# A change to a kernel

A Trainium2 kernel in Tile. Each change is traced through the code before it is run; then its result is given, and at the end why.

## The inputs

From the reference program:

~~~python
D_MODEL = 1024
BATCH = 1
SEQ = 1024
DEPTH = 1
DEC_BATCH = 8
DEC_SEQ = 16
PAST_LEN = 512
CHUNK = 64
EPS = 1e-6
A_CHUNK = 128
A_GROUPS = 8
A_WIDTH = D_MODEL
A_GDIM = A_WIDTH // A_GROUPS
B_HEADS = 4
B_DK = 256
B_DV = 512
B_QK = B_HEADS * B_DK
B_V = B_HEADS * B_DV
ROPE_BASE = 10000.0
SPLITS = (A_WIDTH, 2 * A_WIDTH, 2 * A_WIDTH + B_QK, 2 * A_WIDTH + 2 * B_QK,
          2 * A_WIDTH + 2 * B_QK + B_V, 2 * A_WIDTH + 2 * B_QK + 2 * B_V)
IN_COLS = 2 * A_WIDTH + 2 * B_QK + 2 * B_V + 2 * D_MODEL
P_HEADS = 8
P_NKEYS = 128
P_EXPERTS = P_NKEYS * P_NKEYS
P_DKEY = 256
P_HALF = P_DKEY // 2
P_TOPK = 16
P_BLOCK = 256
kernel_name = "hybrid_sgu_retention_peer_stream_step"
_drawn_inputs = setup_inputs
def setup_inputs(seed: int = 0) -> dict:
    key = jax.random.key(seed)
    ks = jax.random.split(key, 21)
    f = jnp.float32
    nrm = lambda k, shape, scale: jax.random.normal(k, shape, f) * scale
    return {
        "x_prompt": nrm(ks[0], (BATCH, SEQ, D_MODEL), 1.0),
        "x_sample": nrm(ks[1], (DEC_BATCH, DEC_SEQ, D_MODEL), 1.0),
        "state_ret": nrm(ks[2], (DEPTH, DEC_BATCH, B_HEADS, B_DK, B_DV), 0.1),
        "w_in": nrm(ks[3], (DEPTH, D_MODEL, IN_COLS), D_MODEL ** -0.5),
        "w_s": nrm(ks[4], (DEPTH, A_GROUPS, A_CHUNK, A_CHUNK), A_CHUNK ** -0.5),
        "b_s": 1.0 + nrm(ks[5], (DEPTH, A_GROUPS, A_CHUNK), 0.02),
        "g_sgu": 1.0 + nrm(ks[6], (DEPTH, A_WIDTH), 0.02),
        "w_proj_a": nrm(ks[7], (DEPTH, A_WIDTH, D_MODEL), A_WIDTH ** -0.5),
        "w_proj_b": nrm(ks[8], (DEPTH, B_V, D_MODEL), B_V ** -0.5),
        "b_gate": nrm(ks[9], (DEPTH, 2 * D_MODEL), 0.01),
        "w_out": nrm(ks[10], (DEPTH, D_MODEL, D_MODEL), D_MODEL ** -0.5),
        "g_mix": 1.0 + nrm(ks[11], (DEPTH, D_MODEL), 0.02),
        "g_ffn": 1.0 + nrm(ks[12], (DEPTH, D_MODEL), 0.02),
        "w_query": nrm(ks[13], (DEPTH, D_MODEL, P_HEADS * P_DKEY), D_MODEL ** -0.5),
        "sub_keys_1": nrm(ks[14], (DEPTH, P_NKEYS, P_HALF), P_HALF ** -0.5),
        "sub_keys_2": nrm(ks[15], (DEPTH, P_NKEYS, P_HALF), P_HALF ** -0.5),
        "expert_u": nrm(ks[16], (DEPTH, P_EXPERTS, D_MODEL), D_MODEL ** -0.5),
        "expert_v": nrm(ks[17], (DEPTH, P_EXPERTS, D_MODEL), D_MODEL ** -0.5),
        "g_final": 1.0 + nrm(ks[18], (D_MODEL,), 0.02),
    }
def setup_inputs(seed=0):
    import zlib
    import numpy as np
    out = dict(_drawn_inputs(seed))
    spreads = {}
    factors = {'b_s': 8.0,
     'g_sgu': 2.759,
     'b_gate': 8.0,
     'g_ffn': 8.0,
     'w_query': 4.169,
     'sub_keys_1': 4.204,
     'sub_keys_2': 4.248,
     'expert_u': 4.605,
     'expert_v': 4.128,
     'g_final': 2.899}
    for name, (base, spread) in spreads.items():
        noise = np.random.default_rng([zlib.crc32(name.encode()), seed]).standard_normal(out[name].shape)
        drawn = base * np.exp(spread * noise) if base else spread * noise
        out[name] = __import__('jax').numpy.asarray(drawn.astype(out[name].dtype))
    for name, factor in factors.items():
        out[name] = (out[name] * factor).astype(out[name].dtype)
    return out
~~~

## The kernel

This version passes the check below. Parts that the changes do not touch are left out, as marked.

~~~python
from contextlib import ExitStack
import concourse.bass as bass
import concourse.tile as tile
from concourse import mybir
from concourse._compat import with_exitstack
F32 = mybir.dt.float32
F32R = mybir.dt.float32r
BF16 = mybir.dt.bfloat16
I32 = mybir.dt.int32
U32 = mybir.dt.uint32
AF = mybir.ActivationFunctionType
OP = mybir.AluOpType
AX = mybir.AxisListType
P = 128
D = 1024
KD = D // P
NTILE = 9
HEADS, DK, DV = 4, 256, 512
PH, NKEYS, TOPK = 8, 128, 16
HK = PH * TOPK
NB, LS = 8, 16
PAST = 512
EPS = 1e-6
GAMMA = [1.0 - 2.0 ** (-5.0 - h) for h in range(HEADS)]
U_IN, U_PA, U_PB, U_OUT, U_Q, N_UNITS = 0, 80, 88, 104, 112, 128
C_GMIX, C_GSGU, C_BG, C_SK1, C_SK2 = 0, 8, 16, 32, 160
N_VEC = 288
K_KDP, K_EPP, K_DMP, K_TRI, K_IOTA, K_ID = 0, 4, 8, 520, 648, 776
N_CST = 904
S_KDS, S_EPS, S_DMS, S_TRS = 0, 32, 36, 548
N_SMP = 676
GROUPS = [[0], [1, 2, 3, 4], [5, 6, 7, 8]]
JOBS = [("g", 0), ("p", 1), ("g", 2), ("p", 3), ("g", 4), ("p", 7), ("p", 8), ("g", 5), ("g", 6)]
DENSE = [t for kind, t in JOBS if kind == "p"]
TD = len(DENSE) * P
LT = 16
BE = 4
@with_exitstack
def step_kernel(ctx: ExitStack, tc: tile.TileContext, x, state, wall, wst, bs, rows, vec, cst, smp, cosd, sind, euv,
                eud, evd,
                y_p, y_s, st_p, st_s, sgu_s):
    nc = tc.nc
    ctx.enter_context(tc.manual_schedule())
    const = ctx.enter_context(tc.tile_pool(name="const", bufs=1))
    dr = ctx.enter_context(tc.tile_pool(name="dr", bufs=1, space=bass.MemoryType.DRAM))
    peer = ctx.enter_context(tc.tile_pool(name="peer", bufs=1))
    wp = ctx.enter_context(tc.tile_pool(name="wp", bufs=2))
    trunk_sb, trunk_ps = ExitStack(), ExitStack()
    act = trunk_sb.enter_context(tc.tile_pool(name="act", bufs=1))
    gp = trunk_ps.enter_context(tc.tile_pool(name="gp", bufs=2, space=bass.MemoryType.PSUM))
    sp = trunk_ps.enter_context(tc.tile_pool(name="sp", bufs=4, space=bass.MemoryType.PSUM))
    mm, tr = nc.tensor.matmul, nc.tensor.transpose
    cs = const.tile([P, N_CST], F32, name="cs")
    nc.sync.dma_start(cs, cst)
    vc = const.tile([P, N_VEC], F32, name="vc")
    nc.sync.dma_start(vc, vec)
    ident = cs[:, K_ID:K_ID + P]
    sk = [vc[:, C_SK1:C_SK1 + P], vc[:, C_SK2:C_SK2 + P]]
    hb = const.tile([P, 16], F32, name="hb")
    nc.vector.tensor_scalar(hb, vc[:, C_BG:C_BG + 16], 0.5, None, op0=OP.mult)
    epst = const.tile([P, 1], F32, name="epst")
    nc.vector.memset(epst, EPS)
    gfin = const.tile([P, D], F32, name="gfin")
    nc.sync.dma_start(gfin, row_bcast(rows, 2))
    xsp, tsp, ssp = [], [], []
    for i in range(NTILE):
        xsp.append(dr.tile([P, D], F32, name=f"xsp{i}"))
        tsp.append(dr.tile([P, D], F32, name=f"tsp{i}"))
        ssp.append(dr.tile([P, PH, 2 * P], F32, name=f"ssp{i}"))
    pdr = dr.tile([TD // LT, P, NKEYS * LT], F32, name="pdr")
    iota = const.tile([P, TOPK], BF16, name="iota")
    nc.vector.tensor_copy(iota, cs[:, K_IOTA:K_IOTA + TOPK])
    stsp = [dr.tile([P, 2, DV], F32, name=f"stsp{h}") for h in range(HEADS)]
    order = []
    for g in range(len(GROUPS)):
        for h in range(HEADS):
            for b in (8 + h, 12 + h, 16 + 2 * h, 17 + 2 * h, 24 + 2 * h, 25 + 2 * h):
                order += [U_IN + 2 * b, U_IN + 2 * b + 1]
# ... lines 79 to 86 left out
        order += [U_OUT + i for i in range(8)] + [U_Q + i for i in range(16)]
    per = len(order) // len(GROUPS)
    whole = lambda n: len(GROUPS[n // per]) == 1
    NRAW, NPART, NBK = 2, 3, 3
    wst_ = {"take": 0, "load": 0, "split": 0}
    raws, parts = {}, {}
    def load(n):
        u, whole_tag = order[n], ("wraw", "whi", "wlo")[n % 3]
        t = wp.tile([P, 4, 256], F32, name="wraw", **({"tag": whole_tag} if whole(n) else {}),
                    bufs=NPART if whole(n) and n % 3 else NRAW)
        nc.sync.dma_start(t, wall[u])
        return t
    def take():
        n = wst_["take"]
        wst_["take"] += 1
        while wst_["split"] < min(n + 2, len(order)):
# ... lines 103 to 110 left out
            else:
                hi = wp.tile([P, 4, 256], F32R, name="whi", bufs=NPART)
                lo = wp.tile([P, 4, 256], F32R, name="wlo", bufs=NPART)
# ... lines 114 to 118 left out
    def products(w, a):
        return [(w[0], a[0])] if len(a) == 1 else [(w[0], a[0]), (w[1], a[0]), (w[0], a[1])]
    late = []
    def store(out, src, after=2):
        late.append([after, out, src])
    def flush(all_=False):
        for e in late:
            e[0] -= 1
        while late and (all_ or late[0][0] <= 0):
            _, out, src = late.pop(0)
            nc.sync.dma_start(out, src)
    def mm_us(n, parts=3):
        return n / 2400.0 * (4 if parts == 1 else 1)
    def gemm_f(acts, T, base, nk=2):
        ps = gp.tile([P, 2, 512], F32, name="gps")
# ... lines 134 to 144 left out
    def gemm_t(acts, nt, base):
        ps = gp.tile([P, 4, 256], F32, name="gps")
# ... lines 147 to 157 left out
        return ps[:, :nt]
    def split(parts, src, scale=None):
        if scale is None:
            nc.scalar.copy(parts[0], src)
        else:
            nc.scalar.activation(parts[0], src, AF.Copy, scale=scale)
        if len(parts) == 1:
            return
        if scale is None:
            nc.vector.tensor_tensor(parts[1], src, parts[0].bitcast(F32), op=OP.subtract)
        else:
            nc.vector.scalar_tensor_tensor(parts[1], src, scale, parts[0].bitcast(F32), op0=OP.mult, op1=OP.subtract)
    def sumsq(src, dst):
        junk = gp.tile([P, D], F32, name="gps")
        nc.scalar.activation(junk, src, AF.Square, accum_out=dst)
    def rstd_of(r, ssq, n, bias):
        nc.scalar.activation(r, ssq, AF.Sqrt, scale=1.0 / n, bias=bias)
        nc.vector.reciprocal(r, r)
    def pair_tiles(pool, T, tag, k=KD):
        return [pool.tile([P, k, T], F32R if T > P else F32, name=f"{tag}{j}", tag=f"{tag}{j}")
                for j in range(2 if T > P else 1)]
    def trunk(gi):
        tl = GROUPS[gi]
        nt = len(tl)
        T = nt * P
        sample = tl[0] == 0
        hT = pair_tiles(act, T, "h")
        with tc.tile_pool(name="p0", bufs=1) as pl:
            xt = pl.tile([P, nt, D], F32, name="xt")
            ss = pl.tile([P, 4], F32, name="ss")
# ... lines 188 to 193 left out
            for k in range(KD):
                ps = sp.tile([P, 512], F32, name="sps")
# ... lines 196 to 199 left out
        with tc.tile_pool(name="pm", bufs=1) as pm:
            pb = pm.tile([P, KD, T], F32, name="pb")
            with tc.tile_pool(name="p1", bufs=1) as pl:
                yield from retention(pl, tl, nt, T, sample, hT, pb)
            with tc.tile_pool(name="p2", bufs=1) as pl:
# ... lines 205 to 208 left out
        with tc.tile_pool(name="p3", bufs=1) as py:
            tT = pair_tiles(py, T, "y")
            with tc.tile_pool(name="p4", bufs=1) as pl:
                yield from project(pl, tl, nt, T, mT, tT)
                flush(True)
            with tc.tile_pool(name="p5", bufs=1) as pl:
                yield from query(pl, tl, nt, T, tT)
                flush(True)
    def retention(pl, tl, nt, T, sample, hT, pb):
        cosT = pl.tile([P, T], F32, name="cosT")
        sinT = pl.tile([P, T], F32, name="sinT")
        nc.sync.dma_start(cosT, cosd[:, tl[0] * P:tl[0] * P + T])
        nc.sync.dma_start(sinT, sind[:, tl[0] * P:tl[0] * P + T])
        cos2 = cosT[:, None, :].to_broadcast([P, 2, T])
        sin2 = sinT[:, None, :].to_broadcast([P, 2, T])
        if sample:
            cm = pl.tile([P, S_TRS], F32, name="cm")
            nc.sync.dma_start(cm, smp[:, :S_TRS])
            qm = pl.tile([P, 2, NB, 2 * LS], F32, name="qm")
            nc.vector.memset(qm, 0.0)
        def rotary(ps, name):
            a = pl.tile([P, 2, T], F32, name=name)
            b = pl.tile([P, 2, T], F32, name="rot", tag="sg")
            nc.vector.tensor_tensor(a, ps, cos2, op=OP.mult)
            nc.vector.tensor_tensor(b, ps, sin2, op=OP.mult)
            nc.vector.tensor_tensor(a[:, 0], a[:, 0], b[:, 1], op=OP.subtract)
            nc.vector.tensor_tensor(a[:, 1], a[:, 1], b[:, 0], op=OP.add)
            return a
        def finish(o):
            ybT = pair_tiles(pl, T, "y", 4)
            for i in range(nt):
                ps = sp.tile([P, 4, P], F32, name="sps")
                for k in range(4):
                    tr(ps[:, k], o[:, i, k * P:(k + 1) * P], ident)
                split([t[:, :, i * P:(i + 1) * P] for t in ybT], ps)
            return ybT
        def merge_b(ybT, h):
            for cb in range(4):
                dst = pb[:, 2 * cb:2 * cb + 2]
                if h == HEADS - 1:
                    th = pl.tile([P, 2, T], F32, name="th", tag="sg")
# ... lines 250 to 261 left out
        for h in range(HEADS):
# ... lines 263 to 267 left out
            v = pl.tile([P, nt, DV], F32, name="v")
# ... lines 269 to 271 left out
            sc = pl.tile([P, nt, P], F32, name="sc")
            kt = pl.tile([P, nt, 256], F32, name="kt")
            for i, t in enumerate(tl):
                cols = slice(i * P, (i + 1) * P)
                ps = sp.tile([P, 512], F32, name="sps")
# ... lines 277 to 282 left out
                if t == 0:
                    nc.scalar.copy(kt[:, i], ps[:, P:3 * P])
                    for c in range(2):
                        qv = q[:, c, cols].rearrange("p (b a l) -> p b a l", a=2, l=LS)
                        dv = qm[:, c].rearrange("p (b a) m -> p b a m", a=2)
                        for a in range(2):
                            nc.vector.tensor_copy(dv[:, :, a, a * LS:(a + 1) * LS], qv[:, :, a])
                else:
                    nc.scalar.activation(kt[:, i], ps[:, P:3 * P], AF.Copy, scale=cs[:, K_KDP + h:K_KDP + h + 1])
                yield 0.6
            ss = pl.tile([P, 4], F32, name="ss", bufs=2)
            S = None
            if tl[0] > 1:
                S = pl.tile([P, 2, DV], F32, name="S")
                nc.sync.dma_start(S, stsp[h])
            for i, t in enumerate(tl):
                cols = slice(i * P, (i + 1) * P)
                po = sp.tile([P, DV], F32, name="sps")
                if t == 0:
                    mm(po, sc[:, i], v[:, i], start=True, stop=False)
                    for b in range(NB):
                        c0 = S_KDS + h * NB + b
                        for c in range(2):
                            Sb = pl.tile([P, DV], F32, name="Sb", bufs=6)
                            nc.sync.dma_start(Sb, state[b, h, c * P:(c + 1) * P])
                            kb = pl.tile([P, P], F32, name="kb", bufs=2)
                            nc.scalar.activation(kb, kt[:, i, c * P:(c + 1) * P], AF.Copy, scale=cm[:, c0:c0 + 1])
                            pu = sp.tile([P, DV], F32, name="sps")
                            mm(pu, kb, v[:, i], start=True, stop=True)
                            r = 2 * LS * (b // 2)
                            mm(po[r:r + 2 * LS], qm[:, c, b], Sb, start=False, stop=b % 2 == 1 and c == 1)
                            nc.vector.scalar_tensor_tensor(Sb, Sb, GAMMA[h] ** LS, pu, op0=OP.mult, op1=OP.add)
                            store(st_s[b, h, c * P:(c + 1) * P], Sb, 1)
                        yield 3.5
                else:
                    mm(po, sc[:, i], v[:, i], start=True, stop=S is None)
                    pus = []
                    for c in range(2):
                        pu = sp.tile([P, DV], F32, name="sps")
                        mm(pu, kt[:, i, c * P:(c + 1) * P], v[:, i], start=True, stop=True)
                        pus.append(pu)
                    if S is not None:
                        for c in range(2):
                            mm(po, q[:, c, cols], S[:, c], start=False, stop=c == 1)
                        for c in range(2):
                            nc.vector.scalar_tensor_tensor(S[:, c], S[:, c], GAMMA[h] ** P, pus[c],
                                                           op0=OP.mult, op1=OP.add)
                    else:
                        S = pl.tile([P, 2, DV], F32, name="S")
# ... lines 332 to 340 left out
            rr = pl.tile([P, 4], F32, name="rr", bufs=2)
            ep, e = (cm, S_EPS + h) if sample else (cs, K_EPP + h)
            rstd_of(rr[:, :nt], ss[:, :nt], DV, ep[:, e:e + 1])
            for j in range(2):
                ps = yield from gemm_t(hT, nt, U_IN + 2 * (24 + 2 * h + j))
                sg = pl.tile([P, nt, 256], F32, name="sg", tag="sg")
# ... lines 347 to 354 left out
    def gating(pl, tl, nt, T, sample, hT, pb):
        va = pl.tile([P, nt, D], F32, name="va")
        wsb = {}
        if sample:
            trs = pl.tile([P, P], F32, name="trs")
            nc.sync.dma_start(trs, smp[:, S_TRS:S_TRS + P])
            w16 = pl.tile([P, 8, LS], F32, name="w16")
            for n in range(NB):
                nc.sync.dma_start(w16[n * LS:(n + 1) * LS], wst[:, :LS, :LS].rearrange("g m n -> m g n"))
        def prefetch_ws(g):
            if g < 8:
                bsb = pl.tile([P, P], F32, name="bsb", bufs=2)
                nc.sync.dma_start(bsb, row_bcast(bs, slice(g, g + 1)))
                ws = pl.tile([P, P], F32, name="ws", bufs=2)
                if sample:
                    r16 = lambda a: a.rearrange("p (b l) -> p b l", l=LS)
                    nc.vector.tensor_tensor(r16(ws), r16(trs), w16[:, g, None, :].to_broadcast([P, NB, LS]), op=OP.mult)
                else:
                    nc.sync.dma_start(ws, wst[g])
                    nc.vector.tensor_tensor(ws, ws, cs[:, K_TRI:K_TRI + P], op=OP.mult)
                wsb[g] = ws, bsb
# ... lines 376 to 380 left out
        ss = pl.tile([P, 4], F32, name="ss")
# ... lines 382 to 385 left out
        if sample:
            for j in range(2):
                cols = slice(j * 512, (j + 1) * 512)
                grow = pl.tile([P, 512], F32, name="grow", bufs=2)
# ... lines 390 to 393 left out
        for b in range(4):
            ups = yield from gemm_f(hT, T, U_IN + 2 * b)
            for c in range(2):
                g = 2 * b + c
                uT = pl.tile([P, T], F32, name="uT", bufs=2)
# ... lines 399 to 401 left out
                ps = sp.tile([P, 512], F32, name="sps")
                for i, t in enumerate(tl):
                    mm(ps[:, i * P:(i + 1) * P], va[:, i, g * P:(g + 1) * P], ws, start=True, stop=True)
                yt = pl.tile([P, T], F32, name="yt")
# ... lines 406 to 413 left out
        for cb in range(4):
            ps = yield from gemm_f(hT, T, U_IN + 2 * (32 + cb))
            th = []
            for c in range(2):
                j = 2 * cb + c
                th.append(pl.tile([P, T], F32, name="th", tag="uT", bufs=2))
# ... lines 420 to 425 left out
    def project(pl, tl, nt, T, mT, tT):
        grow = pl.tile([P, D], F32, name="grow")
        nc.sync.dma_start(grow, row_bcast(rows, 1))
        x1 = pl.tile([P, nt, D], F32, name="x1")
# ... lines 430 to 435 left out
        ss = pl.tile([P, 4], F32, name="ss")
        for i, t in enumerate(tl):
            sumsq(x1[:, i], ss[:, i:i + 1])
            rstd_of(ss[:, i:i + 1], ss[:, i:i + 1], D, epst)
            tt = pl.tile([P, D], F32, name="tt", bufs=2)
            nc.vector.scalar_tensor_tensor(tt, x1[:, i], ss[:, i:i + 1], grow, op0=OP.mult, op1=OP.mult)
            store(xsp[t], x1[:, i])
            store(tsp[t], tt, 1)
            for j in range(2):
                ps = sp.tile([P, 4, P], F32, name="sps")
# ... lines 446 to 449 left out
    def query(pl, tl, nt, T, tT):
        def scores(h, qh):
            for i, t in enumerate(tl):
                ps = sp.tile([P, 2, P], F32, name="sps")
                for c in range(2):
                    mm(ps[:, c], qh[:, c, i * P:(i + 1) * P], sk[c], start=True, stop=True)
                st = pl.tile([P, 2, P], F32, name="st", bufs=2 * nt)
                nc.scalar.copy(st, ps)
                store(ssp[t][:, h], st.rearrange("p a b -> p (a b)"), 1)
        prev = None
        for h in range(PH):
            qh = pl.tile([P, 2, T], F32, name="qh", bufs=2)
            nc.scalar.copy(qh, (yield from gemm_f(tT, T, U_Q + 2 * h)))
            if prev:
                scores(*prev)
# ... lines 465 to 468 left out
    GB, AHEAD, LAG = 4, 2, 1
    PACE = [4.2]
    ready = set()
    T_ = {}
    def topk_units(kind, t):
        d = T_[t] = {}
        if kind == "g":
            d["x"] = peer.tile([P, D], F32, name="tx", bufs=2)
            nc.sync.dma_start(d["x"], tsp[t])
            d["acc"] = peer.tile([P, D], F32, name="acc", bufs=2)
            nc.sync.dma_start(d["acc"], xsp[t])
            d["idx"] = peer.tile([P, HK], I32, name="idx", bufs=2)
            d["s"] = peer.tile([P, HK], F32, name="sdot", bufs=2)
        d["w"] = peer.tile([P, HK], F32, name="w", bufs=2)
        v12 = peer.tile([P, 2, PH, TOPK], F32, name="v12")
        i12 = peer.tile([P, 2, PH, TOPK], BF16, name="i12")
        tmp = peer.tile([P, P], F32, name="ktmp")
        sc = {}
        def load_s(h):
            if h < PH:
                sc[h] = peer.tile([P, 2 * P], F32, name="s12", bufs=2)
                nc.sync.dma_start(sc[h], ssp[t][:, h])
        def top16(src, tmp, v, ix):
            nc.vector.max(v[:, :8], src)
            nc.vector.max_index(ix[:, :8], v[:, :8], src)
            nc.vector.match_replace(tmp, v[:, :8], src, -3.0e38)
            nc.vector.max(v[:, 8:], tmp)
            nc.vector.max_index(ix[:, 8:], v[:, 8:], tmp)
        load_s(0)
        load_s(1)
        for h in range(PH):
            iu = peer.tile([P, 2, TOPK], U32, name="iu")
            for c in range(2):
                top16(sc[h][:, c * P:(c + 1) * P], tmp, v12[:, c, h], iu[:, c])
            nc.vector.tensor_copy(i12[:, :, h], iu)
            load_s(h + 2)
            yield 2.5
        cand = peer.tile([P, PH, 64], F32, name="cand", tag="oh")
        lo = 0
        for i0, i1, nj in ((0, 1, 16), (1, 4, 8), (4, 8, 4), (8, 16, 1)):
            ni = i1 - i0
            nc.vector.tensor_tensor(cand[:, :, lo:lo + ni * nj].rearrange("p h (i j) -> p h i j", j=nj),
                                    v12[:, 0, :, i0:i1, None].to_broadcast([P, PH, ni, nj]),
                                    v12[:, 1, :, None, :nj].to_broadcast([P, PH, ni, nj]), op=OP.add)
            lo += ni * nj
        vals = peer.tile([P, PH, TOPK], F32, name="vals")
        pos = peer.tile([P, PH, TOPK], U32, name="pos")
        for h in range(PH):
            top16(cand[:, h], tmp[:, :64], vals[:, h], pos[:, h])
# ... lines 518 to 521 left out
        pf, fi = (peer.tile([P, HK], F32, name=n) for n in ("pf", "fi"))
        sh = peer.tile([P, HK], U32, name="sh")
        ij = peer.tile([P, 2, HK], BF16, name="ij")
        ts, stt, tt = nc.vector.tensor_scalar, nc.vector.scalar_tensor_tensor, nc.vector.tensor_tensor
        nc.vector.tensor_copy(pf, pos)
        ts(sh, pos, 3, None, op0=OP.logical_shift_right)
        ts(fi, sh, -1.0, 0.0, op0=OP.add, op1=OP.max)
        ts(sh, pos, 2, None, op0=OP.logical_shift_right)
        stt(fi, sh, -6.0, fi, op0=OP.add, op1=OP.max)
        stt(fi, pf, -48.0, fi, op0=OP.add, op1=OP.max)
        nc.vector.tensor_copy(ij[:, 0], fi)
        tt(pf, pf, fi, op=OP.subtract)
        m = peer.tile([P, HK], F32, name="m", tag="sh")
        for lim, mul, out in ((8.0, 3.0, pf), (4.0, 4.0, pf), (1.0, 8.0, ij[:, 1])):
            ts(m, fi, lim, mul, op0=OP.min, op1=OP.mult)
            tt(out, pf, m, op=OP.subtract)
        yield 2.0
        e = d["e"] = peer.tile([P, 2, HK], F32, name="e12")
        for c in range(2):
            for q in range(2):
                n, hh = HK // 2, PH // 2
                hs = slice(q * n, (q + 1) * n)
                oh = peer.tile([P, n, TOPK], BF16, name="oh")
# ... lines 545 to 550 left out
        if kind == "g":
            stt(m, e[:, 0], float(NKEYS), e[:, 1], op0=OP.mult, op1=OP.add)
            nc.vector.tensor_copy(d["idx"], m)
        w3 = d["w"].rearrange("p (h k) -> p h k", k=TOPK)
        sm = peer.tile([P, PH], F32, name="sm")
        tt(w3, vals, vals[:, :, 0:1].to_broadcast([P, PH, TOPK]), op=OP.subtract)
        nc.scalar.activation(d["w"], d["w"], AF.Exp)
        nc.vector.tensor_reduce(sm, w3, axis=AX.X, op=OP.add)
        nc.vector.reciprocal(sm, sm)
        tt(w3, w3, sm[:, :, None].to_broadcast([P, PH, TOPK]), op=OP.mult)
        yield 1.0
    queue = []
    def dots(t, j, b):
        d = T_[t]
        nc.vector.tensor_tensor_reduce(out=b[:, :D], in0=b[:, :D], in1=d["x"], op0=OP.mult, op1=OP.add,
                                       scale=1.0, scalar=0.0, accum_out=d["s"][:, j:j + 1])
        nc.scalar.activation(d["s"][:, j:j + 1], d["s"][:, j:j + 1], AF.Gelu_apprx_tanh)
        nc.scalar.activation(d["s"][:, j:j + 1], d["s"][:, j:j + 1], AF.Copy, scale=d["w"][:, j:j + 1])
    def gathered(n_left):
        if len(queue) > AHEAD and queue[AHEAD] is not None:
            dots(*queue[AHEAD])
        if len(queue) > AHEAD + LAG:
            last = queue.pop()
            if last is not None:
                t, j, b = last
                d = T_[t]
                nc.vector.scalar_tensor_tensor(d["acc"], b[:, D:], d["s"][:, j:j + 1], d["acc"], op0=OP.mult, op1=OP.add)
                if j == HK - 1:
                    out_norm(d["acc"], d["x"], t)
                    del T_[t]
    def gather(t):
        d = T_[t]
        for j in range(HK):
            b = peer.tile([P, 2 * D], F32, name="gat", bufs=GB)
            nc.gpsimd.indirect_dma_start(out=b, out_offset=None, in_=euv,
                                         in_offset=bass.IndirectOffsetOnAxis(ap=d["idx"][:, j:j + 1], axis=0))
            queue.insert(0, (t, j, b))
            gathered(1)
            yield PACE[0]
    def drain():
        for _ in range(AHEAD + LAG + 1):
            queue.insert(0, None)
            gathered(0)
        queue.clear()
    def expand(t):
        d = T_.pop(t)
        ps = sp.tile([P, 3, P], F32, name="sps")
        tr(ps[:, 0], d["e"][:, 0], ident)
        tr(ps[:, 1], d["e"][:, 1], ident)
        tr(ps[:, 2], d["w"], ident)
        eT = peer.tile([P, 3, P], F32, name="eT")
        nc.scalar.copy(eT, ps)
        io = cs[:, K_IOTA:K_IOTA + P]
        st = None
        def products(c, ab):
            nonlocal st
            if c % 2 == 0:
                st = peer.tile([P, NKEYS, LT], F32, name="gat", bufs=GB)
            for q in range(2):
                ps = sp.tile([P, 4, P], F32, name="sps")
                for j in range(4):
                    mm(ps[:, j], ab[:, 0, 4 * q + j], ab[:, 1, 4 * q + j], start=True, stop=True)
                k = 8 * (c % 2) + 4 * q
                nc.scalar.copy(st[:, :, k:k + 4].rearrange("p e t -> p t e"), ps)
            if c % 2:
                nc.gpsimd.dma_start(pdr[DENSE.index(t) * (P // LT) + c // 2], st.rearrange("p e t -> p (e t)"))
        last = None
        for c in range(2 * P // LT):
            ab = peer.tile([P, 2, 8, P], F32, name="gat", bufs=GB)
            nc.vector.tensor_tensor(ab[:, 1], eT[:, 1, 8 * c:8 * c + 8, None].to_broadcast([P, 8, P]),
                                    io[:, None, :].to_broadcast([P, 8, P]), op=OP.is_equal)
            for j in range(8):
                k = 8 * c + j
                nc.vector.tensor_scalar(ab[:, 0, j], io, eT[:, 0, k:k + 1], eT[:, 2, k:k + 1],
                                        op0=OP.is_equal, op1=OP.mult)
            if last:
                products(*last)
            last = c, ab
            yield 4.0
        products(*last)
    def out_norm(acc, junk, t):
        r = peer.tile([P, 1], F32, name="rfin")
        nc.scalar.activation(junk, acc, AF.Square, accum_out=r)
        rstd_of(r, r, D, epst)
        nc.vector.scalar_tensor_tensor(acc, acc, r, gfin, op0=OP.mult, op1=OP.mult)
        nc.sync.dma_start(y_s if t == 0 else y_p[t - 1], acc)
    expanded = set()
    def jobs():
        pre = None
        for n, (kind, t) in enumerate(JOBS):
            if pre is None:
                while t not in ready:
                    yield None
                pre = topk_units(kind, t)
            for c in pre:
                yield c
            pre = None
            i = 0
            nxt = JOBS[n + 1] if n + 1 < len(JOBS) else (None, None)
            for c in (gather if kind == "g" else expand)(t):
                yield c
                i += 1
                if nxt[1] in ready and i % (4 if kind == "g" else 1) == 0:
                    if pre is None:
                        pre = topk_units(*nxt)
                    next(pre, None)
            if kind == "p":
                expanded.add(t)
            elif nxt[0] != "g":
                drain()
    side = jobs()
    tm = ts = 0.0
    def run_side(limit):
        nonlocal ts
        while ts < limit:
            try:
                c = next(side)
            except StopIteration:
                return
            if c is None:
                ts = limit
                return
            ts += c
    def advance(c):
        nonlocal tm
        tm += c
        flush()
        run_side(tm)
    for gi in range(len(GROUPS)):
        for c in trunk(gi):
            advance(c)
        ready.update(GROUPS[gi])
    trunk_sb.close()
    dq = ctx.enter_context(tc.tile_pool(name="dq", bufs=1))
    dense_sb = ExitStack()
    dt = dense_sb.enter_context(tc.tile_pool(name="dt", bufs=1))
    prep = ExitStack()
    dx = prep.enter_context(tc.tile_pool(name="dx", bufs=2))
    tT = [dt.tile([P, KD, TD], F32R, name=f"tT{j}") for j in range(2)]
    for n, t in enumerate(DENSE):
        xt = dx.tile([P, D], F32, name="dx")
        nc.sync.dma_start(xt, tsp[t])
        for j in range(2):
            ps = sp.tile([P, 4, P], F32, name="sps")
            for k in range(4):
                tr(ps[:, k], xt[:, (4 * j + k) * P:(4 * j + k + 1) * P], ident)
            split([w[:, 4 * j:4 * j + 4, n * P:(n + 1) * P] for w in tT], ps)
    while len(expanded) < len(DENSE):
        c = next(side)
# ... lines 700 to 703 left out
    dp = dense_sb.enter_context(tc.tile_pool(name="dp", bufs=1))
    dps = ctx.enter_context(tc.tile_pool(name="dps", bufs=1, space=bass.MemoryType.PSUM))
    outs = [(n, j) for j in range(2) for n in range(len(DENSE))]
    held, blocked = outs[:6], outs[6:]
    res = {o: dps.tile([P, 512], F32, name=f"res{o[0]}{o[1]}") for o in held}
    oacc = {o: dq.tile([P, 512], F32, name=f"oacc{o[0]}{o[1]}") for o in blocked}
    eu, ev, G, raw = {}, {}, {}, {}
    pt = None
    def fetch(e):
        if e < NKEYS:
            for name, src in (("eu", eud), ("ev", evd)):
                raw[name, e] = wp.tile([P, D], F32, name="wraw", bufs=NRAW)
                nc.sync.dma_start(raw[name, e], src[e].rearrange("p k e -> p (k e)") if name == "eu" else src[e])
    def split_u(e):
        if e < NKEYS:
            eu[e] = [wp.tile([P, D], F32R, name=n, bufs=NPART) for n in ("whi", "wlo")]
            split(eu[e], raw.pop(("eu", e)))
    def split_v(e):
        r = raw.pop(("ev", e))
        ev[e] = []
        for j in range(2):
            h = [dp.tile([P, 512], F32R, name=f"ev{j}{m}", bufs=(2, NBK + 1)[j]) for m in range(2)]
            split(h, r[:, 512 * j:512 * j + 512])
            ev[e].append(h)
    def value(ps, o, e, start, stop):
        n, j = o
        g, w = [p[:, n * P:(n + 1) * P] for p in G[e]], ev[e][j]
        pr = [(g[0], w[0]), (g[0], w[1]), (g[1], w[0])]
        for i, (x, y) in enumerate(pr):
            mm(ps, x, y, start=start and i == 0, stop=stop and i == 2)
    def block(o, es):
        ps = dps.tile([P, 512], F32, name="blk")
        for e in es:
            value(ps, o, e, e == es[0], e == es[-1])
        if es[0] == 0:
            nc.vector.tensor_copy(oacc[o], ps)
        else:
            nc.vector.tensor_tensor(oacc[o], oacc[o], ps, op=OP.add)
# ... lines 742 to 745 left out
    for e in range(NKEYS + 1):
        if e < NKEYS:
            if e % BE == 0:
                pt = dp.tile([P, TD // LT, BE, LT], F32, name="pt", bufs=2)
                nc.sync.dma_start(pt.rearrange("p c e t -> p c (e t)"),
                                  pdr[:, :, e * LT:(e + BE) * LT].rearrange("c p f -> p c f"))
            ps = dps.tile([P, TD], F32, name="S")
# ... lines 753 to 760 left out
            a = dp.tile([P, TD], F32, name="a", bufs=2)
# ... lines 762 to 764 left out
            G[e] = [dp.tile([P, TD], F32R, name=f"g{m}", bufs=NBK + 1) for m in range(2)]
# ... lines 766 to 769 left out
        if e:
            for o in held:
                value(res[o], o, e - 1, e == 1, e == NKEYS)
            if e % NBK == 0 or e == NKEYS:
                es = list(range((e - 1) // NBK * NBK, e))
                if len(blocked) > 0:
                    block(blocked[0], es)
                if len(blocked) > 1:
                    todo.append((blocked[1], es))
            advance(us)
    while todo:
        block(*todo.pop())
    dense_sb.close()
    dx = ctx.enter_context(tc.tile_pool(name="dz", bufs=2))
    for n, t in enumerate(DENSE):
        xt = dx.tile([P, D], F32, name="dx")
        nc.sync.dma_start(xt, xsp[t])
        for j in range(2):
            h = slice(512 * j, 512 * j + 512)
            nc.vector.tensor_tensor(xt[:, h], xt[:, h], oacc[n, j] if (n, j) in oacc else res[n, j], op=OP.add)
        out_norm(xt, dx.tile([P, D], F32, name="djunk"), t)
    run_side(1e9)
def row_bcast(a, r, cols=None):
    v = a[r] if cols is None else a[r, cols]
    return bass.AP(tensor=v.tensor, offset=v.offset, ap=[[0, P]] + [list(p) for p in v.ap])
def constants():
    import numpy as np
# ... lines 797 to 799 left out
    same = (m[:, None] // LS) == (m[None, :] // LS)
    tri = m[None, :] >= m[:, None]
    for h in range(HEADS):
        g = GAMMA[h]
        c[:, K_KDP + h] = g ** (P - 1 - m) / 16
        c[:, K_EPP + h] = EPS / g ** (2 * (m + 1))
        c[:, K_DMP + h * P:K_DMP + (h + 1) * P] = np.where(tri, g ** (-(m[:, None] + 1)) / 16, 0)
        for b in range(NB):
            d[:, S_KDS + h * NB + b] = np.where(m // LS == b, g ** (LS - 1 - m % LS) / 16, 0)
        d[:, S_EPS + h] = EPS / g ** (2 * (m % LS + 1))
        d[:, S_DMS + h * P:S_DMS + (h + 1) * P] = np.where(tri & same, g ** (-(m[:, None] % LS + 1)) / 16, 0)
    c[:, K_TRI:K_TRI + P] = tri
    d[:, S_TRS:S_TRS + P] = tri & same
    c[:, K_IOTA:K_IOTA + P] = m
# ... lines 814 to 816 left out
    ang = (pos.astype(np.float32)[None, :] * inv[:, None]).astype(f)
    return [v.astype(np.float32) for v in (c, d, np.cos(ang), np.sin(ang))]
def units(w):
    r, c = w.shape
    return w.reshape(r // 512, 4, P, c // 256, 256).transpose(3, 0, 2, 1, 4).reshape(-1, P, 4, 256)
_OUTS = [((8, P, D), "float32"), ((P, D), "float32"), ((HEADS, DK, DV), "float32"),
         ((NB, HEADS, DK, DV), "float32"), ((P, D), "float32")]
_SHAPES = [(1, 1024, D), (NB, LS, D), (1, 1, HEADS, DK, DV), (1, NB, HEADS, DK, DV), (1, NB, LS, D)]
def kernel(**inputs):
# ... lines 826 to 847 left out
    for name, v in ins.items():
        v = np.ascontiguousarray(v)
        arrays[f"in_{name}_dram"] = v
        args.append(nc.dram_tensor(f"in_{name}_dram", v.shape, mybir.dt.from_np(v.dtype), kind="ExternalInput").ap())
    for i, (shape, dtype) in enumerate(_OUTS):
        dt = mybir.dt.from_np(np.dtype(dtype))
        args.append(nc.dram_tensor(f"out_{i}_dram", shape, dt, kind="ExternalOutput").ap())
# ... lines 855 to 859 left out
~~~

## The check

Each version is built for the chip and then run in the instruction-level simulator with its race detector on. The run must end, and the outputs must be finite and agree with the reference within bounds. A version can fail by a data race, a semaphore race, a deadlock, NaN or inf, wrong values, a read of memory that it has not written, or a refusal by the build. The simulator fills memory that was never written with NaN and refuses most reads of bytes that still belong to an earlier tile. Tile gives a tile its slot at its first write; tiles of one tag take their slots in the order in which the code first writes them, while other ready work may be reordered; a deadlock over slots is found when the kernel is built.

## Change 1, to the kernel above

~~~diff
--- before.py
+++ after.py
@@ -30,8 +30,8 @@
 S_KDS, S_EPS, S_DMS, S_TRS = 0, 32, 36, 548
 N_SMP = 676
 GROUPS = [[0], [1, 2, 3, 4], [5, 6, 7, 8]]
-JOBS = [("g", 0), ("p", 1), ("g", 2), ("p", 3), ("g", 4), ("p", 7), ("p", 8), ("g", 5), ("g", 6)]
-DENSE = [t for kind, t in JOBS if kind == "p"]
+GATHER, DENSE = [0, 1, 2, 5, 6], [3, 4, 7, 8]
+LATE = [t for t in DENSE if t in GROUPS[-1]]
 TD = len(DENSE) * P
 LT = 16
 BE = 4
@@ -60,8 +60,6 @@
     nc.vector.tensor_scalar(hb, vc[:, C_BG:C_BG + 16], 0.5, None, op0=OP.mult)
     epst = const.tile([P, 1], F32, name="epst")
     nc.vector.memset(epst, EPS)
-    gfin = const.tile([P, D], F32, name="gfin")
-    nc.sync.dma_start(gfin, row_bcast(rows, 2))
     xsp, tsp, ssp = [], [], []
     for i in range(NTILE):
         xsp.append(dr.tile([P, D], F32, name=f"xsp{i}"))
@@ -69,7 +67,7 @@
         ssp.append(dr.tile([P, PH, 2 * P], F32, name=f"ssp{i}"))
     pdr = dr.tile([TD // LT, P, NKEYS * LT], F32, name="pdr")
     iota = const.tile([P, TOPK], BF16, name="iota")
-    nc.vector.tensor_copy(iota, cs[:, K_IOTA:K_IOTA + TOPK])
+    nc.scalar.mul(iota, cs[:, K_IOTA:K_IOTA + TOPK], -1.0)
     stsp = [dr.tile([P, 2, DV], F32, name=f"stsp{h}") for h in range(HEADS)]
     order = []
     for g in range(len(GROUPS)):
@@ -224,6 +222,13 @@
         if sample:
             cm = pl.tile([P, S_TRS], F32, name="cm")
             nc.sync.dma_start(cm, smp[:, :S_TRS])
+            Sbs = {}
+            def load_state(n):
+                for m in range(n if n > 6 else 0, min(n + 1, HEADS * NB * 2)):
+                    Sbs[m] = pl.tile([P, DV], F32, name="Sb", bufs=12)
+                    j, c = divmod(m, 2)
+                    nc.sync.dma_start(Sbs[m], state[j % NB, j // NB, c * P:(c + 1) * P])
+            load_state(5)
             qm = pl.tile([P, 2, NB, 2 * LS], F32, name="qm")
             nc.vector.memset(qm, 0.0)
         def rotary(ps, name):
@@ -303,8 +308,8 @@
                     for b in range(NB):
                         c0 = S_KDS + h * NB + b
                         for c in range(2):
-                            Sb = pl.tile([P, DV], F32, name="Sb", bufs=6)
-                            nc.sync.dma_start(Sb, state[b, h, c * P:(c + 1) * P])
+                            load_state(2 * (h * NB + b) + c + 6)
+                            Sb = Sbs.pop(2 * (h * NB + b) + c)
                             kb = pl.tile([P, P], F32, name="kb", bufs=2)
                             nc.scalar.activation(kb, kt[:, i, c * P:(c + 1) * P], AF.Copy, scale=cm[:, c0:c0 + 1])
                             pu = sp.tile([P, DV], F32, name="sps")
@@ -312,7 +317,7 @@
                             r = 2 * LS * (b // 2)
                             mm(po[r:r + 2 * LS], qm[:, c, b], Sb, start=False, stop=b % 2 == 1 and c == 1)
                             nc.vector.scalar_tensor_tensor(Sb, Sb, GAMMA[h] ** LS, pu, op0=OP.mult, op1=OP.add)
-                            store(st_s[b, h, c * P:(c + 1) * P], Sb, 1)
+                            nc.gpsimd.dma_start(st_s[b, h, c * P:(c + 1) * P], Sb)
                         yield 3.5
                 else:
                     mm(po, sc[:, i], v[:, i], start=True, stop=S is None)
@@ -455,7 +460,11 @@
                     mm(ps[:, c], qh[:, c, i * P:(i + 1) * P], sk[c], start=True, stop=True)
                 st = pl.tile([P, 2, P], F32, name="st", bufs=2 * nt)
                 nc.scalar.copy(st, ps)
-                store(ssp[t][:, h], st.rearrange("p a b -> p (a b)"), 1)
+                st = st.rearrange("p a b -> p (a b)")
+                if t in LATE:
+                    top_keys(t, h, st)
+                else:
+                    store(ssp[t][:, h], st, 1)
         prev = None
         for h in range(PH):
             qh = pl.tile([P, 2, T], F32, name="qh", bufs=2)
@@ -470,6 +479,23 @@
     PACE = [4.2]
     ready = set()
     T_ = {}
+    def top16(src, tmp, v, ix):
+        nc.vector.max(v[:, :8], src)
+        nc.vector.max_index(ix[:, :8], v[:, :8], src)
+        nc.vector.match_replace(tmp, v[:, :8], src, -3.0e38)
+        nc.vector.max(v[:, 8:], tmp)
+        nc.vector.max_index(ix[:, 8:], v[:, 8:], tmp)
+    early = {}
+    def top_keys(t, h, src):
+        if t not in early:
+            early[t] = (peer.tile([P, 2, PH, TOPK], F32, name="v12", bufs=1 + len(LATE)),
+                        peer.tile([P, 2, PH, TOPK], BF16, name="i12", bufs=1 + len(LATE)))
+        v12, i12 = early[t]
+        tmp = peer.tile([P, P], F32, name="ktmp")
+        iu = peer.tile([P, 2, TOPK], U32, name="iu")
+        for c in range(2):
+            top16(src[:, c * P:(c + 1) * P], tmp, v12[:, c, h], iu[:, c])
+        nc.vector.tensor_copy(i12[:, :, h], iu)
     def topk_units(kind, t):
         d = T_[t] = {}
         if kind == "g":
@@ -479,30 +505,20 @@
             nc.sync.dma_start(d["acc"], xsp[t])
             d["idx"] = peer.tile([P, HK], I32, name="idx", bufs=2)
             d["s"] = peer.tile([P, HK], F32, name="sdot", bufs=2)
-        d["w"] = peer.tile([P, HK], F32, name="w", bufs=2)
-        v12 = peer.tile([P, 2, PH, TOPK], F32, name="v12")
-        i12 = peer.tile([P, 2, PH, TOPK], BF16, name="i12")
-        tmp = peer.tile([P, P], F32, name="ktmp")
+        d["w"] = peer.tile([P, HK], F32, name="w", bufs=3)
         sc = {}
         def load_s(h):
             if h < PH:
                 sc[h] = peer.tile([P, 2 * P], F32, name="s12", bufs=2)
                 nc.sync.dma_start(sc[h], ssp[t][:, h])
-        def top16(src, tmp, v, ix):
-            nc.vector.max(v[:, :8], src)
-            nc.vector.max_index(ix[:, :8], v[:, :8], src)
-            nc.vector.match_replace(tmp, v[:, :8], src, -3.0e38)
-            nc.vector.max(v[:, 8:], tmp)
-            nc.vector.max_index(ix[:, 8:], v[:, 8:], tmp)
-        load_s(0)
-        load_s(1)
-        for h in range(PH):
-            iu = peer.tile([P, 2, TOPK], U32, name="iu")
-            for c in range(2):
-                top16(sc[h][:, c * P:(c + 1) * P], tmp, v12[:, c, h], iu[:, c])
-            nc.vector.tensor_copy(i12[:, :, h], iu)
-            load_s(h + 2)
-            yield 2.5
+        if t not in early:
+            load_s(0)
+            load_s(1)
+            for h in range(PH):
+                top_keys(t, h, sc[h])
+                load_s(h + 2)
+                yield 2.5
+        v12, i12 = early.pop(t)
         cand = peer.tile([P, PH, 64], F32, name="cand", tag="oh")
         lo = 0
         for i0, i1, nj in ((0, 1, 16), (1, 4, 8), (4, 8, 4), (8, 16, 1)):
@@ -514,6 +530,7 @@
         vals = peer.tile([P, PH, TOPK], F32, name="vals")
         pos = peer.tile([P, PH, TOPK], U32, name="pos")
         for h in range(PH):
+            tmp = peer.tile([P, P], F32, name="ktmp")
             top16(cand[:, h], tmp[:, :64], vals[:, h], pos[:, h])
             if h % 2:
                 yield 1.5
@@ -566,7 +583,8 @@
                                        scale=1.0, scalar=0.0, accum_out=d["s"][:, j:j + 1])
         nc.scalar.activation(d["s"][:, j:j + 1], d["s"][:, j:j + 1], AF.Gelu_apprx_tanh)
         nc.scalar.activation(d["s"][:, j:j + 1], d["s"][:, j:j + 1], AF.Copy, scale=d["w"][:, j:j + 1])
-    def gathered(n_left):
+    ends = []
+    def gathered():
         if len(queue) > AHEAD and queue[AHEAD] is not None:
             dots(*queue[AHEAD])
         if len(queue) > AHEAD + LAG:
@@ -576,8 +594,12 @@
                 d = T_[t]
                 nc.vector.scalar_tensor_tensor(d["acc"], b[:, D:], d["s"][:, j:j + 1], d["acc"], op0=OP.mult, op1=OP.add)
                 if j == HK - 1:
-                    out_norm(d["acc"], d["x"], t)
+                    ends.append([3, out_norm(d["acc"], d["x"], t)])
                     del T_[t]
+        for e in ends:
+            e[0] -= 1
+        if ends and ends[0][0] == 0:
+            ends.pop(0)[1]()
     def gather(t):
         d = T_[t]
         for j in range(HK):
@@ -585,12 +607,12 @@
             nc.gpsimd.indirect_dma_start(out=b, out_offset=None, in_=euv,
                                          in_offset=bass.IndirectOffsetOnAxis(ap=d["idx"][:, j:j + 1], axis=0))
             queue.insert(0, (t, j, b))
-            gathered(1)
+            gathered()
             yield PACE[0]
     def drain():
-        for _ in range(AHEAD + LAG + 1):
+        for _ in range(AHEAD + LAG + 4):
             queue.insert(0, None)
-            gathered(0)
+            gathered()
         queue.clear()
     def expand(t):
         d = T_.pop(t)
@@ -598,8 +620,10 @@
         tr(ps[:, 0], d["e"][:, 0], ident)
         tr(ps[:, 1], d["e"][:, 1], ident)
         tr(ps[:, 2], d["w"], ident)
-        eT = peer.tile([P, 3, P], F32, name="eT")
-        nc.scalar.copy(eT, ps)
+        eT = peer.tile([P, 4, P], F32, name="eT")
+        nc.scalar.mul(eT[:, :2], ps[:, :2], -1.0)
+        nc.scalar.copy(eT[:, 2], ps[:, 2])
+        nc.scalar.mul(eT[:, 3], ps[:, 2], -1.0)
         io = cs[:, K_IOTA:K_IOTA + P]
         st = None
         def products(c, ab):
@@ -621,43 +645,68 @@
                                     io[:, None, :].to_broadcast([P, 8, P]), op=OP.is_equal)
             for j in range(8):
                 k = 8 * c + j
-                nc.vector.tensor_scalar(ab[:, 0, j], io, eT[:, 0, k:k + 1], eT[:, 2, k:k + 1],
-                                        op0=OP.is_equal, op1=OP.mult)
+                if j % 2:
+                    nc.vector.tensor_scalar(ab[:, 0, j], io, eT[:, 0, k:k + 1], eT[:, 2, k:k + 1],
+                                            op0=OP.is_equal, op1=OP.mult)
+                else:
+                    nc.scalar.activation(ab[:, 0, j], io, AF.Square, scale=-1.0, bias=eT[:, 0, k:k + 1])
+                    nc.scalar.activation(ab[:, 0, j], ab[:, 0, j], AF.Relu, scale=eT[:, 3, k:k + 1],
+                                         bias=eT[:, 2, k:k + 1])
             if last:
                 products(*last)
             last = c, ab
             yield 4.0
         products(*last)
     def out_norm(acc, junk, t):
-        r = peer.tile([P, 1], F32, name="rfin")
+        r = peer.tile([P, 1], F32, name="rfin", bufs=2)
         nc.scalar.activation(junk, acc, AF.Square, accum_out=r)
         rstd_of(r, r, D, epst)
-        nc.vector.scalar_tensor_tensor(acc, acc, r, gfin, op0=OP.mult, op1=OP.mult)
-        nc.sync.dma_start(y_s if t == 0 else y_p[t - 1], acc)
+        nc.sync.dma_start(junk, row_bcast(rows, 2))
+        def end():
+            nc.vector.scalar_tensor_tensor(acc, acc, r, junk, op0=OP.mult, op1=OP.mult)
+            nc.sync.dma_start(y_s if t == 0 else y_p[t - 1], acc)
+        return end
     expanded = set()
     def jobs():
-        pre = None
-        for n, (kind, t) in enumerate(JOBS):
-            if pre is None:
-                while t not in ready:
-                    yield None
-                pre = topk_units(kind, t)
-            for c in pre:
-                yield c
-            pre = None
-            i = 0
-            nxt = JOBS[n + 1] if n + 1 < len(JOBS) else (None, None)
-            for c in (gather if kind == "g" else expand)(t):
-                yield c
-                i += 1
-                if nxt[1] in ready and i % (4 if kind == "g" else 1) == 0:
-                    if pre is None:
-                        pre = topk_units(*nxt)
-                    next(pre, None)
-            if kind == "p":
-                expanded.add(t)
-            elif nxt[0] != "g":
-                drain()
+        left, wait = list(GATHER), [t for t in DENSE]
+        cur = pre = gen = None
+        while left or wait or cur:
+            due = next((t for t in wait if t in ready), None)
+            if gen is None and due is not None:
+                gen = "p", due, topk_units("p", due)
+            if gen is None and left and left[0] in ready and pre is None:
+                gen = "g", left[0], topk_units("g", left.pop(0))
+            if gen:
+                kind, t, units = gen
+                n = 1 if kind == "p" and t in LATE else 4
+                c = None
+                for _ in range(n if cur is None else 1):
+                    c = next(units, None)
+                    if c is None:
+                        break
+                    yield c
+                if c is None:
+                    gen = None
+                    if kind == "g":
+                        pre = t
+                    else:
+                        drain()
+                        for c in expand(t):
+                            yield c
+                        wait.remove(t)
+                        expanded.add(t)
+            if cur is None and pre is not None:
+                cur, pre = gather(pre), None
+            if cur:
+                for _ in range(4 if gen is None or gen[1] not in LATE else 1):
+                    c = next(cur, None)
+                    if c is None:
+                        cur = None
+                        break
+                    yield c
+            elif gen is None and pre is None:
+                yield None
+        drain()
     side = jobs()
     tm = ts = 0.0
     def run_side(limit):
@@ -696,7 +745,7 @@
                 tr(ps[:, k], xt[:, (4 * j + k) * P:(4 * j + k + 1) * P], ident)
             split([w[:, 4 * j:4 * j + 4, n * P:(n + 1) * P] for w in tT], ps)
     while len(expanded) < len(DENSE):
-        c = next(side)
+        c = next(side) or 0.0
         ts += c
         tm += c
     prep.close()
@@ -787,7 +836,7 @@
         for j in range(2):
             h = slice(512 * j, 512 * j + 512)
             nc.vector.tensor_tensor(xt[:, h], xt[:, h], oacc[n, j] if (n, j) in oacc else res[n, j], op=OP.add)
-        out_norm(xt, dx.tile([P, D], F32, name="djunk"), t)
+        out_norm(xt, dx.tile([P, D], F32, name="djunk"), t)()
     run_side(1e9)
 def row_bcast(a, r, cols=None):
     v = a[r] if cols is None else a[r, cols]
@@ -810,7 +859,7 @@
         d[:, S_DMS + h * P:S_DMS + (h + 1) * P] = np.where(tri & same, g ** (-(m[:, None] % LS + 1)) / 16, 0)
     c[:, K_TRI:K_TRI + P] = tri
     d[:, S_TRS:S_TRS + P] = tri & same
-    c[:, K_IOTA:K_IOTA + P] = m
+    c[:, K_IOTA:K_IOTA + P] = -m
     c[:, K_ID:K_ID + P] = np.eye(P)
     pos = np.concatenate([PAST + np.arange(P) % LS, np.arange((NTILE - 1) * P)]).astype(f)
     inv = (1.0 / 10000.0 ** (np.arange(P) / (P - 1.0))).astype(np.float32)
~~~

### Trace

1. The hunks in order.
- `GATHER, DENSE = [0, 1, 2, 5, 6], [3, 4, 7, 8]` and `LATE` = [7, 8] replace `JOBS`. TD stays 512.
- `gfin` goes. `iota` becomes -1 times a now negative `K_IOTA`.
- `load_state` prefetches `Sb` (6 to 12 buffers) and the state store moves to the GpSimd queue.
- Query scores of tiles 7 and 8 go to `top_keys` instead of `ssp`. `v12` and `i12` get 3 buffers, `w` 3, and `ktmp` is made per use.
- `gathered` defers the end of `out_norm` through `ends`, and `drain` runs 7 calls.
- `expand` negates `eT`, adds a fourth plane, and builds half of the one-hots on ScalarE.
- `out_norm` loads `row_bcast(rows, 2)` into `junk` and returns `end`; `rfin` gets 2 buffers.
- `jobs` is rewritten. The dense wait tolerates None, the dense tail calls `end` at once, and the constant becomes `-m`.

2. Iota. The table holds -m, so `nc.scalar.mul(iota, ..., -1.0)` gives m for 0..15, exact in BF16. In `expand`, `io` is -m and `eT[:, :2]` is -e, so `is_equal` matches when m = e. The uses of `iota` in `topk_units` are left out, but its values are unchanged.

3. ScalarE one-hot. Square of (-1 * -m + -e) is (m-e)^2. Relu with scale -w and bias w gives w at a distance of 0, 0 at a distance of 1, and for larger distances w(1-d), which is negative and clamped. w is a softmax and so is not negative. The Trainium skill's ScalarE page gives func(scale * in + bias) with per-partition pointers, and both pointers are [P, 1]. This closes correctly.

4. `load_state(5)` loads m = 0..5. The first loop call has n = 6, and `range(n if n > 6 else 0, ...)` starts at 0, so 0..5 are loaded again along with 6. Does this break slots? Writes number 6 + 7 = 13 against 12 slots. The thirteenth needs the first copy of m = 0, which has only its DMA and no reader, so it frees. The later copies replace the dictionary entries and hold the same data. For n = 7 the range is 7..7, and for n = 69 it is empty. Indices: m = 2(8h+b)+c gives j = 8h+b, so `state[j % NB, j // NB]` is state[b, h]. Wasteful, but right.

5. `Sb` reuse. The load of m+6 takes the slot of m-6, whose reader chain (matmul, in-place vector op, GpSimd store) was written earlier. The added growth is 12 KiB in the group with T = 128, whose tiles are a quarter of the others'.

6. Space. `gfin` frees 4096 bytes. Added are `v12` 2048, `i12` 1024, `w` 512, `eT` 512 and one padded `rfin`. Growth is about 32 bytes, and the full total cannot be formed.

7. `early`. `top_keys` creates the pair under t. `topk_units` calls it for the other tiles and pops the pair after. For 7 and 8, `query` has run all heads before `ready.update`. At most one generator is active besides 7 and 8, which matches 3 buffers.

8. Timing of `end`. `gathered` keeps three entries after each pop. Entry j = 127 of one tile is popped at the next tile's j = 2, where `ends.append([3, ...])` is followed by a decrement in the same call, to 2. j = 3 gives 1, and j = 4 gives 0 and emits `end`. A new `cur` makes 4 calls (j = 0..3) when `gen` is None, then the next iteration starts a topk for the following tile. Its `tx` and `acc` writes (2 buffers) need the slots that the pending `end` still reads.

9. Example for step 8: tile 6 is the fifth `tx` and needs tile 2's slot, while `end` of tile 2 is written after it, at gather(5) j = 4. Is that a cycle? `end` of tile 2 needs `acc`, `r` and `junk` of tile 2 only, and nothing of tile 6. If other ready work may pass the blocked write, `end` runs and the slot frees. If the queues kept strict written order, the `tx` load on sync would block the `s12` loads, VectorE would wait for those in `top16`, and `end` would sit behind them. `manual_schedule()` is entered, and its effect on this is not printed. The stated rule lets ready work be reordered, so a deadlock stays possible rather than shown.

10. `drain`. Seven calls pop three entries, and `end` comes at the fifth. Before `expand`, all live `gat` buffers are therefore released.

11. `jobs` after group 0. gen = g0, then pre = 0, then cur = gather(0). After group 1, p3 and p4 take priority through `due`, then g1 and g2. After group 2, `due` picks 7 and 8 before g5, since the due test stands first and only one `gen` exists. Hence `wait` is empty before g5 starts.

12. The last trips. g5 finishes and pre = 5; when the earlier gather is exhausted, cur = gather(5) and pre = None. After j = 0..3 the next iteration runs `gen = "g", left[0], topk_units("g", left.pop(0))`, so `left` becomes []. While cur is set, one unit runs per 4 gathers. gather(5) has 128 steps, so 31 more iterations remain. The printed units number 8 + 4 + 1 + 1, plus a few left out.

13. Suspicion: does tile 6 get its gather? Once its units finish, pre = 6. `if cur is None and pre is not None` cannot fire while gather(5) runs. When `next(cur, None)` returns None, `cur = None` and the inner loop breaks. The test is then `while left or wait or cur`: [] or [] or None, which is false. Neither `pre` nor `gen` is in it, so the loop leaves with pre = 6 (or with `gen` still unfinished, if the unprinted units are many).

14. Could an earlier path avoid this? Only if cur were None when g6 ends, which would take pre at once. But g6 can start only after pre = 5 has become cur, and gather(5) still has 124 steps. If g6 outlasted gather(5), the loop would also leave. For tiles 1, 2 and 5, `left` is not empty at the matching exit test: while g5 is pending, `left` is [6]. So only tile 6 is lost, on every pace.

15. Consequence. The final `drain()` flushes tile 5. gather(6) is never created, so `out_norm` for t = 6 is never called. The only writer of `y_p[5]` is `nc.sync.dma_start(y_s if t == 0 else y_p[t - 1], acc)`; the dense tail covers only 3, 4, 7 and 8. The 128 rows `y_p[5]` are never written.

16. Remaining places. `junk` is rewritten by the broadcast DMA after Square and read in `end`; both accesses are on tracked tiles. The dense tail's `()` runs at once. `next(side) or 0.0` cannot spin, since all tiles are ready by then.

17. Weighing. Certain on every schedule is the missing gather of tile 6, which leaves `y_p[5]` unwritten; unwritten memory holds NaN, so the output should show NaN. The slot cycle of step 9 would come first, at the build, if written order were strict, but the stated reordering argues against it. The forecast is a failure by NaN in an output, with a slot deadlock as the second possibility.

Verdict before the run: it produces NaN or inf (chance of passing: 3 in 100).

### Result

The version deadlocked.

~~~text
DeadlockException: Deadlock detected!
Tile gat_25807 (needed by I-25810, InstDMACopy from kernel.py::607) is waiting for a slot of tag 'gat' (without tag= or offset=, a tile's tag is its name) of pool 'peer' (bufs=4); all of that tag's slots are held by gat_25645, gat_25653, gat_25684, gat_25797.
Tile tx_25740 (needed by I-25741, InstDMACopy from kernel.py::503) is waiting for a slot of tag 'tx' (without tag= or offset=, a tile's tag is its name) of pool 'peer' (bufs=2); all of that tag's slots are held by tx_13886, tx_20731.
Tile blk_25871 (needed by I-25872, InstMatmult from kernel.py::782) is waiting for a slot of tag 'blk' (without tag= or offset=, a tile's tag is its name) of pool 'dps' (bufs=1); all of that tag's slots are held by blk_25786.
If the tiles on a line above must be live at the same time, raise bufs= for their tag or give some of them another tag.
  line 904, in kernel: with tile.TileContext(nc) as tc:
~~~

## Trying a fix

Step 9's cycle: tx_25740 waits for tx_13886 or tx_20731, the older awaiting `end`; gat_25807 and blk_25871 stall behind the blocked VectorE. The top-k must start only once `ends` is empty. Step 13's lost gather is mended in the loop test.

~~~diff
--- before.py
+++ after.py
@@ -671,9 +671,9 @@
         left, wait = list(GATHER), [t for t in DENSE]
         cur = pre = gen = None
-        while left or wait or cur:
+        while left or wait or cur or gen or pre is not None:
             due = next((t for t in wait if t in ready), None)
             if gen is None and due is not None:
                 gen = "p", due, topk_units("p", due)
-            if gen is None and left and left[0] in ready and pre is None:
+            if gen is None and left and left[0] in ready and pre is None and not ends:
                 gen = "g", left[0], topk_units("g", left.pop(0))
             if gen:
~~~

A new gather issues j = 0 to 3, leaving `ends` filled; the gate lets j = 4 write `end` before the next `tx` load. A gather that fills `ends` empties it at j = 4, and `drain` leaves it empty too, so the gate cannot stick with `cur` empty. The widened test keeps tile 6 until its gather runs. Remaining risks are the tight space total, another slot order reached only now, and left-out lines; a pass is likelier than not. Chance of passing: 77 in 100.

The patched version passed the check.

The pass confirms that, with both lines, the build completes and outputs agree; no run split them or went on a chip. The gate cures the fault: `end` is written before the `tx` load. Where one gather directly follows another, it writes the start of the next top-k four gather steps later. The gate cannot stick because `ends` stays filled only between j = 2 and j = 4, or until `drain`. `load_state` could read `n > 5`, sparing six repeated loads.

## Why change 1 failed

The deciding rule is that each engine keeps the written order under `tc.manual_schedule()`; the stuck set bears it out: `tx_25740` holds back the `s12` loads behind it on sync, `top16` on VectorE waits for those, and the `end` that would free the slot stands behind `top16`. Before the change `out_norm` was emitted whole, and `drain()` emitted it for every gathered tile but 5 before the next gather began. The only adjacent gathers, tiles 5 and 6, end `JOBS`, so no further `tx` load followed them.

On a chip. The build stops while the instructions are being ordered, so no program exists and nothing reaches a chip.

The trace in hindsight. Step 9 reached the very cycle and then dropped it: "The stated rule lets ready work be reordered, so a deadlock stays possible rather than shown". The printed `ctx.enter_context(tc.manual_schedule())` speaks for written order; the error was to set aside the queue order that step 9 had just followed. Step 17 then ranked a run-time fault above a build fault. A slip in step 3 changes nothing: with d as the distance, the value before the clamp is w(1 - d^2), not w(1-d), and Relu still gives 0.

Steps 13 to 15 look right on the code, but the build stopped before that loss could show. The patched version mends it with `or gen or pre is not None`, and no run tried that line alone.

To carry over. When the last reader of a tile is deferred by a count of steps, place that read among the written instructions of its engine, and check whether the next load of the same tag, with work of that engine waiting on it or on a load queued behind it, is written ahead of that read with all slots taken. Where the schedule is manual, do not rely on reordering to free the slot.
